# A change to a kernel

A Trainium2 kernel in raw Bass. Each change is traced through the code before it is run; then its result is given, and at the end why.

## The inputs

From the reference program:

~~~python
D_MODEL = 1024
BATCH = 1
SEQ = 128
DEPTH = 2
DEC_BATCH = 1
DEC_SEQ = 512
PAST_LEN = 128
GRID_W = 64
CHUNK = 128
N_MIXERS = 2
N_A = (DEPTH + 1) // 2
N_B = DEPTH // 2
A_HEADS = 4
A_DV = D_MODEL // A_HEADS
A_DK = A_DV // 2
A_IN = 2 * A_HEADS * A_DK + 2 * A_HEADS * A_DV + 4 * A_HEADS
A_FBIAS_LO = 3.0
A_FBIAS_HI = 6.0
B_HEADS = 8
B_DK = D_MODEL // B_HEADS
B_DV = 2 * D_MODEL // B_HEADS
B_IN = 2 * B_HEADS * B_DK + 2 * B_HEADS * B_DV
B_DECAY_BASE = 5.0
ROPE_BASE = 10000.0
D_FF = ((8 * D_MODEL // 3 + 127) // 128) * 128
CONV_W = 3
EPS = 1e-6
kernel_name = 'hybrid_mlstm_retention_diffusion_step'
F32 = jnp.float32
_drawn_inputs = setup_inputs
def setup_inputs(seed: int = 0) -> dict:
    key = jax.random.key(seed)
    ks = jax.random.split(key, 32)
    nrm = lambda k, shape, s: jax.random.normal(k, shape, F32) * s
    f_bias = jnp.linspace(A_FBIAS_LO, A_FBIAS_HI, A_HEADS, dtype=F32)
    b_gate = nrm(ks[10], (N_A, 4, A_HEADS), 0.1)
    b_gate = b_gate.at[:, 1].add(f_bias).at[:, 3].add(f_bias)
    decay = B_DECAY_BASE + jnp.arange(B_HEADS, dtype=F32) + nrm(ks[14], (N_B, 2, B_HEADS), 0.1)
    return {
        'x_prompt': nrm(ks[0], (BATCH, SEQ, D_MODEL), 1.0),
        'x_sample': nrm(ks[1], (DEC_BATCH, DEC_SEQ, D_MODEL), 1.0),
        'state_mlstm_C': nrm(ks[2], (DEC_BATCH, N_A, 2, A_HEADS, A_DK, A_DV), 0.5),
        'state_mlstm_n': nrm(ks[3], (DEC_BATCH, N_A, 2, A_HEADS, A_DK), 0.5),
        'state_mlstm_m': nrm(ks[4], (DEC_BATCH, N_A, 2, A_HEADS), 1.0),
        'state_ret_S': nrm(ks[5], (DEC_BATCH, N_B, 2, B_HEADS, B_DK, B_DV), 1.0),
        'c': nrm(ks[6], (DEC_BATCH, D_MODEL), 1.0),
        'c_ctx': nrm(ks[7], (D_MODEL,), 1.0),
        'norm_gain': 1.0 + nrm(ks[8], (DEPTH, 4, D_MODEL), 0.02),
        'ada_w': nrm(ks[9], (DEPTH, D_MODEL, 6 * D_MODEL), 0.5 * D_MODEL ** -0.5),
        'ada_b': nrm(ks[11], (DEPTH, 6 * D_MODEL), 0.1),
        'ml_w_in': nrm(ks[12], (N_A, D_MODEL, A_IN), D_MODEL ** -0.5),
        'ml_b_gate': b_gate,
        'ml_norm': 1.0 + nrm(ks[13], (N_A, A_HEADS, A_DV), 0.02),
        'ml_w_out': nrm(ks[15], (N_A, A_HEADS * A_DV, D_MODEL), (A_HEADS * A_DV) ** -0.5),
        'ret_w_in': nrm(ks[16], (N_B, D_MODEL, B_IN), D_MODEL ** -0.5),
        'ret_decay': decay,
        'ret_norm': 1.0 + nrm(ks[17], (N_B, B_HEADS, B_DV), 0.02),
        'ret_w_out': nrm(ks[18], (N_B, B_HEADS * B_DV, D_MODEL), (B_HEADS * B_DV) ** -0.5),
        'ffn_w_up': nrm(ks[19], (DEPTH, D_MODEL, 2 * D_FF), D_MODEL ** -0.5),
        'ffn_conv': nrm(ks[20], (DEPTH, CONV_W, 2 * D_FF), 0.5),
        'ffn_conv_b': nrm(ks[21], (DEPTH, 2 * D_FF), 0.02),
        'ffn_w_down': nrm(ks[22], (DEPTH, D_FF, D_MODEL), D_FF ** -0.5),
    }
def setup_inputs(seed=0):
    import zlib
    import numpy as np
    out = dict(_drawn_inputs(seed))
    spreads = {}
    factors = {'ml_norm': 7.803, 'ret_norm': 8.0, 'ffn_conv_b': 4.188}
    for name, (base, spread) in spreads.items():
        noise = np.random.default_rng([zlib.crc32(name.encode()), seed]).standard_normal(out[name].shape)
        drawn = base * np.exp(spread * noise) if base else spread * noise
        out[name] = __import__('jax').numpy.asarray(drawn.astype(out[name].dtype))
    for name, factor in factors.items():
        out[name] = (out[name] * factor).astype(out[name].dtype)
    return out
~~~

## The kernel

This version passes the check below. Parts that the changes do not touch are left out, as marked.

~~~python
from contextlib import ExitStack, contextmanager
import math
import numpy as np
import concourse.bass as bass
from concourse import mybir
F32 = mybir.dt.float32
F32R = mybir.dt.float32r
ACT = mybir.ActivationFunctionType
ALU = mybir.AluOpType
ds = bass.ds
P = 128
D_MODEL = 1024
KT = D_MODEL // P
# ... lines 14 to 23 left out
A_HEADS, B_HEADS = 4, 8
# ... lines 25 to 59 left out
def hybrid_step(nc, x_prompt, x_sample, st_C, st_n, st_m, st_S, c_lat, c_ctx, norm_gain, ada_w, ada_b,
# ... lines 61 to 63 left out
    with ExitStack() as ctx:
# ... lines 65 to 94 left out
        h_both = sb("h_both", [P, 2 * KT, TOK], dt=F32R)
# ... lines 96 to 106 left out
        with ExitStack() as place:
            hT = sb("hT", [P, 2 * B_HEADS, TOK], place)
        hT_low = sb("hT_low", [P, 2 * B_HEADS, TOK], mixer, F32R)
# ... lines 110 to 148 left out
        zcol = sb("zcol", [P, 2, B_HEADS], ret_mem)
        cdcol = sb("cdcol", [P, 2, B_HEADS], ret_mem)
        XI = sb("XI", [P, 2, B_HEADS, P], ret_mem)
# ... lines 152 to 155 left out
        sb("turn_hole", [P, 4 * B_HEADS], turn_mem)
# ... lines 157 to 211 left out
        hth_ready, htl_ready = sem("hth_ready"), sem("htl_ready")
# ... lines 213 to 216 left out
        state_in, ds_full, st_ready, state_out = sem("state_in"), sem("ds_full"), sem("st_ready"), sem("state_out")
        ret_state_in = sem("ret_state_in")
        o_full, o_free, var_ready, hstd_ready = sem("o_full"), sem("o_free"), sem("var_ready"), sem("hstd_ready")
        hn_ready, ht_full, h_ready = sem("hn_ready"), sem("ht_full"), sem("h_ready")
# ... lines 221 to 228 left out
        GROUPS = [A_HEADS // 2, B_HEADS // 2]
        HK = [A_HEADS * DK, B_HEADS * DK]
        HV = [A_HEADS * DV, B_HEADS * DV]
# ... lines 232 to 273 left out
        def _(sp):
# ... lines 275 to 354 left out
            for layer in range(DEPTH):
# ... lines 356 to 403 left out
                else:
# ... lines 405 to 435 left out
                    sp.wait_ge(o_full, CH * A_HEADS + B_HEADS)
# ... lines 437 to 478 left out
            sp.wait_ge(state_out, 16 * (4 * A_HEADS + 2 * B_HEADS))
            sp.wait_ge(m_out, 32)
        @block.gpsimd
        def _(pool):
# ... lines 483 to 527 left out
            for layer in range(DEPTH):
                if layer == 0:
# ... lines 530 to 534 left out
                    with nc.allow_non_contiguous_dma(reason="a few gate columns and biases"):
                        gw = ml_w_in[0, :, 2 * HK[0] + 2 * HV[0]:].rearrange("(k p) m -> p k m", p=P)
                        for d in range(2):
                            for kind in range(2):
                                s = (2 * d + kind) * A_HEADS
                                pool.dma_start(wg[:, :, kind, 32 * d:32 * d + A_HEADS],
                                               gw[:, :, s:s + A_HEADS]).then_inc(ml_in, 16)
                                at = 64 * kind + 32 * d
                                pool.dma_start(gbias[at:at + A_HEADS, 0:1],
                                               ml_b_gate[0, 2 * d + kind, :].unsqueeze(1)).then_inc(ml_in, 16)
                            pool.dma_start(m0col[32 * d:32 * d + A_HEADS, :],
# ... lines 546 to 572 left out
                    with nc.allow_non_contiguous_dma(reason="one number a partition"):
                        for d in range(2):
                            pool.dma_start(new_m[0, 0, d, :].unsqueeze(1), m0col[32 * d:32 * d + A_HEADS, :]
                                           ).then_inc(m_out, 16)
                    for h in range(A_HEADS):
# ... lines 578 to 594 left out
                if layer == 1:
                    pool.wait_ge(state_out, 64 * A_HEADS + 32 * B_HEADS)
# ... lines 597 to 599 left out
        def _(a):
# ... lines 601 to 653 left out
            def high_h(k, heads):
                a.wait_ge(h_ready, heads)
                a.activation(h_both[:, k, :], hT[:, k, :], ACT.Copy).then_inc(hth_ready, 1)
# ... lines 657 to 679 left out
            def ada_row_out(part):
                if part in P_EARLY:
                    a.wait_ge(early_made[1], KT // 2 * part)
                elif part == P_OUT:
                    a.wait_ge(early_made[1], KT // 2 * part)
                elif part == P_GAP:
# ... lines 686 to 690 left out
                elif part == P_TURN:
# ... lines 692 to 760 left out
            for layer in range(DEPTH):
# ... lines 762 to 793 left out
                        if first and t == 3:
                            ada_row_out(P_EARLY[0])
                        if t == CH - 1:
                            high_unit(0, 2)
                    if first:
                        ada_row_out(P_EARLY[1])
                    if after:
                        after()
                def evac_gate(t):
                    s = pj(t // 2)
                    if t == 0:
                        a.wait_ge(h_ready, gaten.now())
                        gaten.add(2)
                    a.activation(gt[:, t, :].rearrange("p (b t) -> p b t", b=2), PJ[:, s, :, 0:HALF],
                                 ACT.Sigmoid if layer == 0 else ACT.Silu).then_inc(pj_free[s], 1)
                def head_std():
                    hd.add()
                    a.wait_ge(var_ready, hd.now())
                    a.activation(hstd[:, :], mv[:, :, 1], ACT.Sqrt, bias=eps[:, 0:1]).then_inc(hstd_ready, 1)
                if layer == 0:
                    for g in range(GROUPS[0]):
                        evac_qkv(g == 0)
                        if g == 0:
                            a.wait_ge(rowT_full, 1)
                            a.activation(eqcol[:, :, :].rearrange("p c r -> p (c r)"), AT[:, 3, 0:CH * 64], ACT.Exp
                                         ).then_inc(bcol_ready, 1)
                        for hh in range(2):
                            h = 2 * g + hh
                            a.wait_ge(arg_ready, h + 1)
                            a.activation(W[:, :, :, :].rearrange("p d c l -> p (d c l)"),
                                         W[:, :, :, :].rearrange("p d c l -> p (d c l)"), ACT.Exp)
                            for d in range(2):
                                bc = chunks(2 * d)
                                for c in range(1, CH):
                                    a.activation(winter[:, d, c - 1, :], bc[:, c, :], ACT.Exp,
                                                 bias=bound[:, d, 1, c:c + 1])
                            a.activation(wsdec[:, :, :, :], bound[:, :, 2:4, :], ACT.Exp).then_inc(exp_ready, 1)
                            evac_gate(3 * hh)
                            a.wait_ge(exp_ready, h + 1)
                            a.wait_ge(score_full, h + 1)
                            for d in range(2):
                                for c in range(CH):
                                    ins = a.activation(kz[d][:, c, :], chunks(2)[:, c, :], ACT.Copy,
                                                       scale=wsdec[:, d, 0, c:c + 1])
                            ins.then_inc(kz_ready, 1)
                            if hh == 0:
                                high_unit(1, 3)
                                evac_gate(1)
                            a.wait_ge(out_staged, h + 1)
                            for d in range(2):
                                a.dma_start(new_C[0, 0, d, h], Cout[:, d, 0:DV]).then_inc(state_out, 16)
                                with nc.allow_non_contiguous_dma(reason="one number a partition"):
                                    a.dma_start(new_n[0, 0, d, h, :].unsqueeze(1), Cout[:, d, DV:DV + 1]).then_inc(state_out, 16)
                            head_std()
                            if g + 1 < GROUPS[0]:
                                high_unit(hh, hh)
                            if hh == 0:
                                evac_gate(2)
                    a.wait_ge(state_out, 64 * A_HEADS)
                    high_to(1)
                    for k in range(2 * A_HEADS - 2):
                        high_h(k, A_HEADS - 1)
                else:
                    scn_h, stg = Tally(), Tally()
                    scn_h.n, stg.n = A_HEADS, A_HEADS
                    def ret_group(g, last, after=None, led=False):
                        evac_qkv(after=after, led=led)
                        for hh in range(2):
                            a.wait_ge(score_full, scn_h.add())
                            for d in range(2):
                                a.dma_start(Sst[:, d, 0, :], st_S[0, 0, d, ds(g * 2 + hh, 1)].rearrange(
                                    "a k v -> (a k) v")).then_inc(ret_state_in, 16)
                            for d in range(2):
                                ins = a.activation(kz[d][:, :, :], chunks(2), ACT.Copy,
                                                   scale=zcol[:, d, ds(g * 2 + hh, 1)])
                            ins.then_inc(kz_ready, 1)
                            if hh == 0:
# ... lines 871 to 886 stand in the diff
                            head_std()
                            if not last:
                                high_unit(hh, hh)
                            elif hh == 0:
                                high_unit(2, 0)
                            if hh == 0:
                                evac_gate(2)
                    ret_group(0, False, ret_tables, True)
                    with loop(a, GROUPS[1] - 2, pjn=(pjn, 18), f0=(free[0], 9), f1=(free[1], 9), **per(4, 4, CH, CH),
                              gate=(gaten, 2), hd=(hd, 2), sc=(scn_h, 2), stg=(stg, 2),
                              **{f"l{s}": (landed[s], (2, 2, 1, 1)[s]) for s in range(SLOTS)}) as g:
                        ret_group(g + 1, False)
                    ret_group(GROUPS[1] - 1, True)
                a.wait_ge(h_ready, A_HEADS + layer * B_HEADS)
                a.dma_start(xT[:, :, :], x_saved_dram).then_inc(x_back, 16)
                gap = 2 * layer
                if layer == 0:
                    landed[0].add()
                    for k in range(2 * A_HEADS - 2, 2 * A_HEADS):
                        high_h(k, A_HEADS)
                    high_to(2)
                    for m in range(OUT0_FULL):
                        s = pj(0)
                        for b in range(2):
                            square_y(0, 2 * m + b, PJ[:, s, b, 0:HALF])
                        a.activation(uT[:, m, :].rearrange("p (b t) -> p b t", b=2), PJ[:, s, :, 0:HALF], ACT.Copy
                                     ).then_inc(pj_free[s], 1)
                    a.wait_ge(htl_ready, KT)
                    high_to(3)
                    for t in range(2 * OUT0_HALF):
                        b, m = t // OUT0_HALF, OUT0_FULL + t % OUT0_HALF
                        i = t - OUT0_HALF
                        if i >= 0:
                            step_of_half(0, i)
                        y_half(0, 2 * OUT0_FULL + t, m, b, pj(m // 2))
                        if i == 2:
                            high_weights(0)
                        if i == 3:
                            ada_row_out(P_OUT)
                    step_of_half(0, OUT0_HALF)
                    second_half(0, lambda: high_weights(1))
                else:
                    for k in range(2 * B_HEADS - 2, 2 * B_HEADS):
                        high_h(k, A_HEADS + B_HEADS)
                    for u in range(2 * KT):
                        if u < len(OUT1_SLOT):
                            a.wait_ge(made[OUT1_SLOT[u]], outs[OUT1_SLOT[u]].add())
                        else:
                            a.wait_ge(early_made[u % 2], (OUT1_N + u) // 2 + 1)
                        pjn.add()
                        s = (pjn.n - 1) % 2
                        free[s].add()
                        if u == KT - 1:
                            y_half(2, u, u % KT, u // KT, s)
                        if u + 2 < 2 * KT:
                            high_out1(u + 2)
                        elif u + 2 == 2 * KT:
                            high_weights(0)
                        if u != KT - 1:
                            y_half(2, u, u % KT, u // KT, s)
                        if u == KT:
                            ada_row_out(P_TURN)
                        if u >= KT - 1:
                            step_of_half(2, u - KT + 1)
                    second_half(2, lambda: high_weights(1))
                def up_pair(t, tile, s_in, led=False, early=False):
                    if early:
                        high_weights(s_in, back=-2)
                    for b in range(2):
                        if led:
                            a.wait_ge(made[s_in], outs[s_in].add())
                            taps_done = lead_taps, 2 * layer + 1
                        else:
                            s = pj(s_in)
                            taps_done = pj_free[s], free[s].now()
                        a.activation(conv[:, b, :].rearrange("p (b t) -> p b t", b=2),
                                     lead_more[b] if led else PJ[:, s, :, 0:HALF],
                                     ACT.Identity, scale=cols[:, ds(t + (COL_CONV + (layer * 3 + 1) * 2 * FT + b * FT), 1)],
                                     bias=cols[:, ds(t + (COL_CONVB + layer * 2 * FT + b * FT), 1)]).then_inc(conv_begun, 1)
# ... lines 966 to 968 left out
                        elif not early:
# ... lines 970 to 980 left out
                for kind, turns, first in FFN:
# ... lines 982 to 992 left out
                    elif first == 0:
# ... lines 994 to 997 left out
                    else:
# ... lines 999 to 1001 left out
                        for n in range(1, DOWN_HALF):
# ... lines 1003 to 1007 left out
                            if n != KT:
                                if n + 2 < DOWN_HALF:
                                    high_weights(j, DOWN_WIDE)
                                elif n + 2 == DOWN_HALF and layer == 0:
# ... lines 1012 to 1030 left out
        def _(v):
# ... lines 1032 to 1072 left out
            def split_half(gap, b, first, last):
                layer, sub = ((0, 1), (1, 0), (1, 1))[gap]
                for n in range(first, last):
# ... lines 1076 to 1104 left out
            def low_h(k):
                v.wait_ge(hth_ready, [0, 2 * A_HEADS][layer] + k + 1)
                low = h_both[:, KT + k, :] if layer == 0 else hT_low[:, k, :]
                v.tensor_tensor(low, hT[:, k, :], h_both[:, k, :].bitcast(F32), ALU.subtract).then_inc(htl_ready, 1)
# ... lines 1109 to 1169 left out
            for layer in range(DEPTH):
# ... lines 1171 to 1231 left out
                def ret_tables():
                    B = B_HEADS
# ... lines 1234 to 1248 left out
                def ret_diagonal():
                    v.wait_ge(ret_exp, 3)
                    link(v.tensor_tensor(Dm[:, :, :], Dm[:, :, :], ident.unsqueeze(1).to_broadcast([P, B_HEADS, P]), ALU.add))
                norm_col = [COL_MLN, COL_RETN][layer]
                def head_tail(tile, hh, col, gates, from_psum, split_next, turning=()):
# ... lines 1254 to 1265 left out
                    for k in turning:
                        low_h(k)
# ... lines 1268 to 1280 left out
                if layer == 0:
                    for h in range(A_HEADS):
# ... lines 1283 to 1304 left out
                                v.tensor_scalar(bound[:, d, 1, 2:CH], bc[:, 1:CH - 1, edge], -1.0, None, ALU.mult)
                                v.tensor_scalar(bound[:, d, 1, 1:2], m0, -1.0, None, ALU.mult)
                                ins = v.memset(bound[:, d, 1, 0:1], 0.0)
                            else:
                                v.tensor_scalar(bound[:, d, 1, 1:CH - 1], bc[:, 2:CH, edge], -1.0, None, ALU.mult)
                                v.tensor_scalar(bound[:, d, 1, CH - 1:CH], m0, -1.0, None, ALU.mult)
                                ins = v.memset(bound[:, d, 1, 0:1], 0.0)
                        link(ins)
                        for d in range(2):
                            r = 32 * d + h
                            v.tensor_tensor(bound[:, d, 2, :], bcol[:, :, r], bound[:, d, 0, :], ALU.add)
                            ins = v.tensor_tensor(bound[:, d, 3, :], bound[:, d, 0, :], bound[:, d, 1, :], ALU.add)
                        ins.then_inc(arg_ready, 1)
                        v.wait_ge(exp_ready, h + 1)
                        v.wait_ge(score_full, h + 1)
                        for d in range(2):
                            ins = v.tensor_tensor(W[:, d, :, :], W[:, d, :, :], chunks(0), ALU.mult)
                        ins.then_inc(p_ready, 1)
                        v.wait_ge(state_in, 64 * (h + 1))
                        if h > 0:
                            v.wait_ge(state_out, 64 * h)
                        for d in range(2):
                            v.wait_ge(ds_full, 2 * h + d + 1)
                            ins = v.tensor_copy(Cout[:, d, :], AT[:, 0, 0:DV + 1])
                            if d == 1:
                                ins.then_inc(out_staged, 1)
                            for n in range(1, 4):
                                c = n if d == 0 else CH - n
                                ins = (v.scalar_tensor_tensor(Cst[:, d, n, :], Cst[:, d, n - 1, :],
                                                            wsdec[:, d, 1, c:c + 1], AT[:, n, 0:DV + 1],
                                                            ALU.mult, ALU.add))
                                if n < 3:
                                    link(ins)
                            ins.then_inc(st_ready, 1)
                        if hh == 0:
                            low_unit(1)
                        for c in range(CH):
                            b = 2 * (c % 2)
                            v.wait_ge(o_full, CH * h + c + 1)
                            den = AT[:, b:b + 2, DV]
                            link(v.scalar_tensor_tensor(dn[:, :], den, -1.0, eqcol[:, c, h:h + 33:32], ALU.mult, ALU.max))
                            link(v.tensor_tensor(dn[:, :], den, dn[:, :], ALU.max))
                            link(v.reciprocal(dn[:, :], dn[:, :]))
                            link(v.tensor_scalar(hn[:, c, :], AT[:, b, 0:DV], dn[:, 0:1], None, ALU.mult))
                            v.scalar_tensor_tensor(hn[:, c, :], AT[:, b + 1, 0:DV], dn[:, 1:2], hn[:, c, :],
                                                   ALU.mult, ALU.add).then_inc(o_free, 1)
                            v.wait_ge(o_free, CH * h + c + 1)
                            ins = v.bn_stats(stats[:, c, :], hn[:, c, :])
                        link(ins)
                        head_tail(2 * h, hh, norm_col + 2 * h, EVACS_BEFORE_ML + 9 * (h // 2) + 8 + hh, False,
                                  hh if h < A_HEADS - 2 else None, range(2) if h == A_HEADS - 1 else ())
                else:
                    scnt, dcnt, ocnt, gcount, swn = (Tally() for _ in range(5))
                    scnt.n = A_HEADS
                    dcnt.n = 2 * A_HEADS
                    ocnt.n = CH * A_HEADS
                    gcount.n = EVACS_BEFORE_RET
                    sin_n, sout_n = Tally(), Tally()
                    sout_n.n = 64 * A_HEADS
                    def ret_group(g, last, first=False):
                        for s in (2, 3):
                            low_unit(s)
                        if first:
                            ret_tables()
                        v.wait_ge(swap_in, swn.add(64))
                        cos = rope[:, 0:SAMPLE].unsqueeze(1).to_broadcast([P, 4, SAMPLE])
                        sin = rope[:, SAMPLE:].unsqueeze(1).to_broadcast([P, 4, SAMPLE])
                        v.tensor_tensor(swapped[:, :, :], swapped[:, :, :], sin, ALU.mult)
                        link(v.tensor_tensor(qk[:, :, PROMPT:TOK], qk[:, :, PROMPT:TOK], cos, ALU.mult))
                        v.tensor_tensor(qk[:, :, PROMPT:TOK], qk[:, :, PROMPT:TOK], swapped[:, :, :],
                                        ALU.add).then_inc(rope_ready, 1)
                        low_unit(0)
                        for hh in range(2):
                            head = g * 2 + hh
                            hd.add()
                            if first and hh == 0:
                                ret_diagonal()
                            v.wait_ge(score_full, scnt.add())
                            v.tensor_tensor(Pm[:, :, :], chunks(0), Dm[:, ds(head, 1), :].to_broadcast([P, CH, P]),
                                            ALU.mult).then_inc(p_ready, 1)
                            v.wait_ge(ds_full, dcnt.add())
                            v.wait_ge(ret_state_in, sin_n.add(32))
                            v.wait_ge(state_out, sout_n.now())
                            sout_n.add(32)
                            for d in range(2):
                                ins = v.tensor_copy(Sout[:, d, :], ATf[:, d * 1024:d * 1024 + DV])
                            ins.then_inc(out_staged, 1)
                            for n in range(1, 4):
                                for d in range(2):
                                    at = d * 1024 + n * DV
                                    ins = v.scalar_tensor_tensor(Sst[:, d, n, :], Sst[:, d, n - 1, :],
                                                                 cdcol[:, d, ds(head, 1)],
                                                                 ATf[:, at:at + DV], ALU.mult, ALU.add)
                                if n < 3:
                                    link(ins)
                            ins.then_inc(st_ready, 1)
# ... lines 1401 to 1410 stand in the diff
                                ins = v.bn_stats(stats[:, c, :], ATf[:, c * DV:(c + 1) * DV])
                            link(ins)
                            gcount.add(8 if hh == 0 else 1)
                            head_tail(g * 4 + 2 * hh, hh, g * 4 + (norm_col + 2 * hh), gcount.now(), True,
                                      (2 if hh == 0 else None) if last else hh, range(8, 10) if last and hh == 1 else ())
                    ret_group(0, False, True)
                    with loop(v, GROUPS[1] - 2, own=(own, 9), hd=(hd, 2), sc=(scnt, 2), dc=(dcnt, 2), oc=(ocnt, 2),
                              gc=(gcount, 9), sw=(swn, 64), si=(sin_n, 64), so=(sout_n, 64), h0=(highs[0], 3),
                              h1=(highs[1], 3)) as g:
                        ret_group(g + 1, False)
                    ret_group(GROUPS[1] - 1, True)
                    pjn.add(18 * GROUPS[1] - 2)
                    for s in range(SLOTS):
                        outs[s].add(GROUPS[1] * (4, 4, CH, CH)[s])
                if layer == 0:
                    low_to(1)
                    for k in range(2, 2 * A_HEADS):
                        low_h(k)
                    low_to(2)
                    low_to(3)
                    v.wait_ge(x_back, 16)
                    for i in range(OUT0_HALF + 1):
                        if i == 4:
                            v.wait_ge(made[2], outs[2].now(-4))
                            low_weights(0)
                        step_of_half(0, i)
                    def parameters():
                        modulate(P_OUT)
                        pre_factor(1, 0)
                        low_weights(1)
                    second_half(0, parameters)
                    modulate(P_GAP)
                    post_factor(1, 0)
                    pjn.add(OUT0_FULL + 2 * OUT0_HALF)
                    outs[0].add(OUT0_FULL)
                    for s in range(1, SLOTS):
                        outs[s].add(4)
                    for s in (2, 3):
                        outs[s].add()
                else:
                    for k in range(10, 2 * B_HEADS):
                        low_h(k)
                    for u in range(2 * KT):
                        if u + 2 < 2 * KT:
                            low_out1(u + 2)
                        if u == KT - 1:
                            v.wait_ge(x_back, 32)
                        if u == KT + 2:
                            modulate(P_TURN)
                            pre_factor(1, 1)
                            post_factor(1, 1)
                        if u == 2 * KT - 2:
                            low_weights(0)
                        if u >= KT - 1:
                            step_of_half(2, u - KT + 1)
                    second_half(2, lambda: low_weights(1))
                    pjn.add(2 * KT)
                    for s in range(SLOTS):
                        outs[s].add(OUT1_SLOT.count(s))
                def taps(t, b, led=False):
                    if led:
                        src, done = lead_more[b], lead_taps
                    else:
                        s = pjn.n % 2
                        pjn.add()
                        src, done = PJ[:, s, :, 0:HALF], pj_free[s]
                    v.wait_ge(conv_begun, cvn.add())
                    pieces = ((0, 0, 1, PROMPT), (0, PROMPT, (HALF - PROMPT) // GRID_W, GRID_W),
                              (1, 0, HALF // GRID_W, GRID_W))
                    for tap in (0, 2):
                        scalar = cols[:, ds(t + (COL_CONV + (layer * 3 + tap) * 2 * FT + b * FT), 1)]
                        for bank, lo, n, w in pieces:
                            z = src[:, bank, lo:lo + n * w].rearrange("p (r w) -> p r w", w=w)
                            o = conv[:, b, bank * HALF + lo:bank * HALF + lo + n * w].rearrange("p (r w) -> p r w", w=w)
                            o, z = (o[:, :, 1:w], z[:, :, 0:w - 1]) if tap == 0 else (o[:, :, 0:w - 1], z[:, :, 1:w])
                            ins = v.scalar_tensor_tensor(o, z, scalar, o, ALU.mult, ALU.add)
                        if tap == 0:
                            link(ins)
# ... lines 1489 to 1509 left out
                v.wait_ge(state_out, 64 * A_HEADS + layer * 32 * B_HEADS)
# ... lines 1511 to 1559 left out
        def _(pe):
# ... lines 1561 to 1745 left out
            for layer in range(DEPTH):
# ... lines 1747 to 1768 left out
                def project_piece(s, m, ks, slot=0):
                    for k in ks:
                        for n, (w, x) in enumerate(((w_high[slot], u_high), (w_high[slot], u_low), (ring_low[slot], u_high))):
                            for b in range(2):
                                ins = pe.matmul(PJ[:, s, b, 0:HALF], w[:, k * 256 + m * P:k * 256 + (m + 1) * P],
                                                x[:, k, b * HALF:(b + 1) * HALF],
                                                start=(k == 0 and n == 0), stop=(k == KT - 1 and n == 2))
                    if ks[-1] == KT - 1:
                        ins.then_inc(made[slot], 1)
                def turn_in_gate():
                    split_unit(1)
                    s = pj_slot()
                    project_piece(s, 0, range(0, KT - 2), 1)
                    turn_back()
                    project_piece(s, 0, range(KT - 2, KT), 1)
# ... lines 1784 to 1854 left out
                if layer == 0:
# ... lines 1856 to 1858 left out
                    for g in range(GROUPS[0]):
                        last = g == GROUPS[0] - 1
# ... lines 1861 to 1866 left out
                            pe.wait_ge(mod_ready, P_EARLY[1] + 1)
                        for hh in range(2):
                            h = 2 * g + hh
                            if h == 0:
                                pe.wait_ge(mlc_in, 16)
                            pe.wait_ge(h_ready, h)
                            for d in range(2):
                                sel = mlc[0:64, (2 + 4 * d + h) * P:(3 + 4 * d + h) * P]
                                pe.matmul(ATf[:, 1024 * d:1024 * d + 512], sel, rM[:, 0:512], start=True, stop=True)
                                ins = pe.matmul(ATf[:, 1024 * d + 512:1024 * d + TOK + 1], sel, rM[:, 512:TOK + 1],
                                                start=True, stop=True)
                            ins.then_inc(bc_full, 1)
                            gate(3 * hh)
                            pe.wait_ge(exp_ready, h + 1)
                            scores(hh)
                            in_pieces = not (hh == 1 and last)
                            if in_pieces:
                                if hh == 1:
                                    split_unit(0)
                                piece_slot = pj_slot()
                                project_piece(piece_slot, 1 - hh, range(0, 4))
                            else:
                                out_ahead((0, (0, 1, 2)))
                            pe.wait_ge(p_ready, h + 1)
                            pe.wait_ge(kz_ready, h + 1)
                            pe.wait_ge(ml_zero, 5)
                            for d in range(2):
                                if d == 1 and in_pieces:
                                    project_piece(piece_slot, 1 - hh, range(4, 6))
                                elif d == 1:
                                    out_ahead((0, (3, 4)))
                                pe.wait_ge(st_ready, 2 * h + d)
                                for n in range(4):
                                    c = n if d == 0 or n == 0 else CH - n
                                    ins = pe.matmul(AT[:, n, 0:DV + 1], kz[d][:, c, :], vt[:, c, hh, :], start=True, stop=True)
                                ins.then_inc(ds_full, 1)
                            if in_pieces:
                                project_piece(piece_slot, 1 - hh, range(6, KT))
                            else:
                                out_ahead((0, (5,)), (1, (0,)))
                            pe.wait_ge(st_ready, 2 * h + 2)
                            pe.wait_ge(qz_ready, 2 * h + 2)
                            for c in range(CH):
                                if c >= 2:
                                    pe.wait_ge(o_free, CH * h + c - 1)
                                for d in range(2):
                                    o = AT[:, 2 * (c % 2) + d, 0:DV + 1]
                                    ins = pe.matmul(o, W[:, d, c, :], vt[:, c, hh, :], start=True, stop=(c == 0))
                                    if c:
                                        ins = pe.matmul(o, qz[d][:, c - 1, :], Cst[:, d, c - 1 if d == 0 else CH - 1 - c, :],
                                                        start=False, stop=True)
                                ins.then_inc(o_full, 1)
                            if hh == 0:
                                turn_in_gate()
                            elif not last:
                                q_tile(1)
                            else:
                                out_ahead((1, (1, 2, 3, 4, 5)))
                            if hh == 1:
                                turn_back()
                else:
                    split_unit(0)
                    full[1].add()
                    lead_pair(1, w_high[0], ring_low[0], (0, P), 256, 0, None, more=ring_low[1])
                    hrn.n = scn.n = A_HEADS
                    stc.n, qzn.n = 2 * A_HEADS, 2 * A_HEADS
                    pe.wait_ge(ml_zero, 6)
                    def ret_group(last, led=False):
                        kv(None, led)
                        pe.wait_ge(rope_ready, ron.add())
                        for hh in range(2):
                            pe.wait_ge(h_ready, hrn.now())
                            hrn.add()
                            scores(hh)
                            gate_slot = None
                            if hh == 0:
                                gate(0)
                            elif not last:
# ... lines 1945 to 1951 stand in the diff
                                for n in range(4):
                                    c = n if d == 0 or n == 0 else CH - n
                                    at = d * 1024 + n * DV
                                    ins = pe.matmul(ATf[:, at:at + DV], kz[d][:, c, :], vt[:, c, hh, 0:DV],
                                                    start=True, stop=True)
                            ins.then_inc(ds_full, 1)
                            if hh == 0:
                                gate(1)
# ... lines 1960 to 1966 stand in the diff
                                o = ATf[:, c * DV:(c + 1) * DV]
                                ins = pe.matmul(o, Pm[:, c, :], vt[:, c, hh, 0:DV], start=True, stop=(c == 0))
                                if c:
                                    for d in range(2):
                                        ins = pe.matmul(o, qz[d][:, c - 1, :], Sst[:, d, c - 1 if d == 0 else CH - 1 - c, :],
                                                        start=False, stop=(d == 1))
                            ins.then_inc(o_full, 1)
                            if hh == 0:
                                turn_in_gate()
                            elif not last:
                                q_tile(1)
                            else:
                                out_ahead_split((0, range(8)), (1, range(6)))
                            if hh == 1:
                                turn_back()
                    ret_group(False, True)
                    with loop(pe, GROUPS[1] - 2, pjn=(pjn, 18), f0=(free[0], 9), f1=(free[1], 9), h=(hrn, 2), sc=(scn, 2),
                              st=(stc, 2), qz=(qzn, 4), hn=(hnn, 2), ro=(ron, 1), sp0=(splits[0], 3), sp1=(splits[1], 3),
                              **per(2, 2, 1, 1)):
                        ret_group(False)
                    ret_group(True)
                    out_ahead_split((1, range(6, 8)), (0, range(8, 10)), (1, range(8, 10)))
                if layer == 0:
                    pe.wait_ge(h_ready, A_HEADS)
                    out_ahead((0, range(KT - 2, KT)), (1, range(KT - 2, KT)))
                    late = 2 * KT
                    def gap_step(k):
                        nonlocal late
                        if GAP_FROM[k] == "hT":
                            early_step(late, P_GAP, k)
                            late += 1
                        else:
                            n = 0 if GAP_FROM[k] == "turn0" else 1
                            ada_step(P_GAP, k, 2 + n, turn[n])
                    for t in range(2 * OUT0_HALF):
                        b, m = t // OUT0_HALF, OUT0_FULL + t % OUT0_HALF
                        j = m // 2
                        if b == 0 and m % 2 == 0:
                            split_unit(j)
                        def before(k):
                            if t == 0:
                                pe.wait_ge(htl_ready, k + 1)
                            if t == OUT0_HALF and k == 5:
                                y_stat(0, 0)
                            if t == OUT0_HALF + 4 and k == KT - 1:
                                x_stat_first(0)
                            if t == 2 * OUT0_HALF - 1 and k == KT - 2:
                                y_stat(0, 1)
                            if t == 2 * OUT0_HALF - 1 and k == KT - 1:
                                y_stat_more(0)
                        half_tile(OUT0_HIGH[j], ring_low[j], KT, (m % 2) * P, 2 * P, h_both[:, 0:KT, :], h_both[:, KT:, :],
                                  pj_slot(), b, before).then_inc(made[j], 1)
                        if 2 <= t < 2 + KT:
                            early_step(late, P_OUT, t - 2)
                            late += 1
                        elif t == 2 + KT:
                            ada_turn(P_OUT)
                            gap_step(0)
                        elif t == 3 + KT:
                            gap_step(1)
                    pe.wait_ge(l_split[0], splits[0].add())
                    lead_pair(0, w_high[0], w_low[0], (0, KT * P), P, 0,
                              lambda k: gap_step(k) if k >= GAP_EARLY else None, lambda: ada_turn(P_GAP), more=w_low[1])
                else:
                    out_ahead_split((0, range(10, 2 * KT)), (1, range(10, 2 * KT)))
                    early_step(TURN_N, P_TURN, 0)
                    for u in range(2, 2 * KT):
                        j, b = u % 2, u // KT
                        if u < len(OUT1_SLOT):
                            split_unit(OUT1_SLOT[u])
                            low, tile_made = ring_low[OUT1_SLOT[u]], made[OUT1_SLOT[u]]
                        else:
                            pe.wait_ge(l_split[j], splits[j].add())
                            low, tile_made = turn_low[j], early_made[j]
                        def before(k):
                            if u == KT and k == 6:
                                y_stat(2, 0)
# ... lines 2044 to 2057 left out
                for kind, turns, first in FFN:
# ... lines 2059 to 2109 left out
                    elif first == 0:
# ... lines 2111 to 2141 left out
_OUTS = [(1, PROMPT, D_MODEL), (1, SAMPLE, D_MODEL), (1, 1, 2, A_HEADS, DK, DV), (1, 1, 2, A_HEADS, DK),
         (1, 1, 2, A_HEADS), (1, 1, 2, B_HEADS, DK, DV)]
def shape_constants():
# ... lines 2145 to 2151 left out
    for d in range(2):
        for h in range(A_HEADS):
# ... lines 2154 to 2187 left out
~~~

## The check

Each version is built for the chip and then run in the instruction-level simulator with its race detector on. The run must end, and the outputs must be finite and agree with the reference within bounds. A version can fail by a data race, a semaphore race, a deadlock, NaN or inf, wrong values, a read of memory that it has not written, or a refusal by the build. The simulator fills memory that was never written with NaN and refuses most reads of bytes that still belong to an earlier tile.

## Change 1, to the kernel above

~~~diff
--- before.py
+++ after.py
@@ -871,16 +871,18 @@
                                 high_unit(1, 3)
                                 evac_gate(0)
                                 evac_gate(1)
+                            elif not last:
+                                evac_gate(3)
                             else:
-                                evac_gate(3)
-                                if last:
-                                    for k in range(4):
-                                        high_h(k, A_HEADS + B_HEADS - 1)
+                                a.wait_ge(ds_full, 2 * A_HEADS + B_HEADS)
+                                for k in range(4):
+                                    high_h(k, A_HEADS + B_HEADS - 1)
                             a.wait_ge(out_staged, stg.add())
                             for d in range(2):
                                 a.dma_start(new_S[0, 0, d, ds(g * 2 + hh, 1)].rearrange("a k v -> (a k) v"),
                                             Sout[:, d, :]).then_inc(state_out, 16)
                             if last and hh == 1:
+                                evac_gate(3)
                                 high_unit(3, 1)
                                 for k in range(4, 2 * B_HEADS - 2):
                                     high_h(k, A_HEADS + B_HEADS - 1)
@@ -1401,10 +1403,10 @@
                             if hh == 0:
                                 low_unit(1)
                             elif last:
-                                for k in range(6):
+                                for k in range(4):
                                     low_h(k)
                                 low_unit(3)
-                                for k in range(6, 8):
+                                for k in range(4, 8):
                                     low_h(k)
                             v.wait_ge(o_full, ocnt.add())
                             for c in range(CH):
@@ -1945,7 +1947,7 @@
                                 gate(3)
                             else:
                                 gate_slot = pj_slot()
-                                project_piece(gate_slot, 1, range(0, 5), 1)
+                                project_piece(gate_slot, 1, range(0, 4), 1)
                             pe.wait_ge(p_ready, scn.add())
                             pe.wait_ge(kz_ready, scn.now())
                             for d in range(2):
@@ -1960,7 +1962,7 @@
                             elif not last:
                                 q_tile(0)
                             else:
-                                project_piece(gate_slot, 1, range(5, KT), 1)
+                                project_piece(gate_slot, 1, range(4, KT), 1)
                             pe.wait_ge(st_ready, stc.add())
                             pe.wait_ge(qz_ready, qzn.add(2))
                             for c in range(CH):
~~~

### Trace

1. Hunks in order.
 - ACT, `ret_group`: for `last and hh == 1`, `evac_gate(3)` moves below the `new_S` DMAs. `high_h(0..3)` now follow a new wait `ds_full >= 2 * A_HEADS + B_HEADS`. Touches `ds_full`, `h_both[:, 0:4]`, `hT`, `hth_ready`, `PJ`, `gt`, `pj_free`.
 - DVE: `low_h` split 6+2 becomes 4+4 around `low_unit(3)`. Touches `hT_low`, `htl_ready`, `ring_low[3]`.
 - PE: the first gate piece is `range(0, 4)` instead of `range(0, 5)`. Touches `PJ[gate_slot]`, `u_high`, `u_low`.
 - PE: the second piece is `range(4, KT)`, i.e. k = 4..7.

2. ACT control flow. With `last` false and hh = 1, the branch `elif not last: evac_gate(3)` gives the same sequence as before, both for group 0 and for the looped groups 1 and 2. With `last` true and hh = 0, the first branch runs unchanged. Only group 3, hh = 1 (head 7) changes. It is traced once, outside the `loop`, so the constant in the wait needs no loop register.

3. The value in the new wait. Layer 0 increments `ds_full` inside `for d in range(2)`, so 4 heads give 8. In layer 1 the increment stands after the d loop, once a head: head 0 gives 9, head 3 gives 12, head 7 gives 16. DVE starts `dcnt.n = 2 * A_HEADS` and adds one a head, also reaching 16 at head 7. The new constant is 2*4 + 8 = 16. Only PE increments are printed, and they come from one in-order matmul stream, so 16 can be met only by head 7's last state matmul. A second waiting engine changes nothing in the count.

4. Can that wait block forever? PE reaches the increment after `h_ready` (hrn 11), scores, `pj_slot()`, the first piece, `p_ready` and `kz_ready`. ACT has already issued `ins.then_inc(kz_ready, 1)` for head 7 before the new wait. `p_ready` comes from DVE after `score_full`; DVE does not wait there for `hth_ready` or for gate 3. `pj_slot()` takes a `PJ` buffer for gate 3; the gate tiles before it were evacuated by `evac_gate(0)`, `evac_gate(1)` and, at the end of hh = 0, `evac_gate(2)`. All three precede head 7 on ACT. No cycle arises.

5. Now the delayed evacuation. ACT waits `out_staged` first. DVE gives it after `ds_full` 16, `ret_state_in` and the earlier `state_out`. The `ret_state_in` DMAs for this head were issued by ACT before its kz activations, and the earlier `state_out` ones in preceding heads. Neither needs gate 3. PE meanwhile runs `project_piece(gate_slot, 1, range(4, KT), 1)` with `made[1]` incremented, since `ks[-1] == KT - 1`. That meets the wait inside `pj`. PE then needs `st_ready` and `qz_ready`; `st_ready` comes from DVE before any `low_h`. The line that makes `qz_ready` is left out.

6. Is a `pj_free` increment needed earlier than it now comes? PE's next use of `PJ` after gate 3 is `out_ahead_split((0, range(8)), (1, range(6)))`, behind the `o_full` increment. ACT reaches `evac_gate(3)` without `o_full`, so the slot is eventually freed. DVE's `head_tail` takes `gcount.now()` as its gate count; it stands after the `o_full` wait, and ACT's `evac_gate(3)` does not depend on it. `head_std()` still follows the evacuation.

7. Accumulation over the split. k = 0..3 then k = 4..7 go to one `PJ[:, s, b, 0:HALF]`, with `start` only at k = 0, n = 0 and `stop` at k = 7, n = 2. The state matmuls in between write `ATf`, with their own starts. The Trainium skill's PSUM page says a first matmul clears bits only in its own bank and quadrants; `ATf` and `PJ` are distinct tensors, so the partial sum stays. Every k occurs exactly once.

8. The early overwrite. Formerly `high_h(0..3)` followed `evac_gate(3)`, so all of gate 3's matmuls had finished. Now they may write `h_both[:, 0:4, :]` while PE still reads `u_high[:, 4:8]`, `u_low[:, 4:8]`, `w_high[1]` and `ring_low[1]`. Does `h_both` share bytes with `u_high` or `u_low`? The definitions are left out. If they are its two halves in tile order, `high_h(k)` for k = 0..3 hits `u_high[:, 0:4]`, read only by the first piece. That piece precedes the head-7 state matmuls; the Trainium skill's TensorE page says matmuls complete in program order, so `ds_full` 16 covers those reads. If they are separate, there is no conflict. Writes to tiles 4..13 still follow `evac_gate(3)`, hence the last read of tiles 4..7 of either operand.

9. Are the sources ready? `high_h(0..3)` waits `h_ready` 11 and reads tiles of heads 0 and 1, complete long before. PE already waited 11 for head 7's scores.

10. DVE's lows. `low_h(k)` in layer 1 waits `hth_ready` 8 + k + 1. ACT's order is 0..3, then 4..13, then 14 and 15: low 0 needs 9, low 3 needs 12, low 4 needs 13. Each increment comes from the matching k. `low_h(0..3)` can now run during the second gate piece, writing `hT_low[:, 0:4]`. That tensor is allocated right after the `place` scope of `hT`, with equal shape, so likely over the same bytes. The subtraction then is in place at equal indices, and ACT's read of `hT[:, k]` precedes it through `hth_ready`. The second piece reads `u_*`, `w_high[1]` and `ring_low[1]`; the attention matmuls that follow could already overlap these lows before the change.

11. DVE order 0..3, `low_unit(3)`, 4..7 against ACT order high 0..3, `evac_gate(3)`, `high_unit(3, 1)`, high 4..13. `low_unit(3)` needs `high_unit(3, 1)`, which precedes high 4 on ACT. The new order matches ACT's more closely than the old one, where low 4 and 5 waited beyond it. k = 0..7 are all covered, then 8 and 9 in `head_tail`, and 10..15 later, so `htl_ready` keeps its tile order.

12. Does `high_unit(3, 1)` overwrite `w_high[1]` under the second piece? It still stands after `evac_gate(3)`, whose `made[1]` wait closes that read. The `PJ` and `outs` tallies advance in the same sequence, since `high_h` touches none of them.

13. Weighing. No printed dependency closes a cycle, and the semaphore totals agree. The riskiest new access is ACT's write of `h_both[:, 0:4, :]` under the unfinished gate 3. It is closed by `a.wait_ge(ds_full, 2 * A_HEADS + B_HEADS)` together with `range(0, 4)` on PE. What remains is an unprinted layout of `h_both` or a hidden waiter that took `hth_ready` to mean gate 3 was finished; that would show as a data race. The forecast is a pass.

Verdict before the run: it passes the check (chance of passing: 87 in 100).

### Result

The version passed the check. It also gave the right result on a Trainium2 chip.

## Why change 1 passed

A near version failed with a data race:

~~~text
RaceCondition: Single-core race (core 0)
WRITE(h_both) without proper synchronization with prior op READ(h_both) which is PE instruction #8011, but this WRITE is only synchronized with PE instructions through #8006.
Prior Instruction I-11856 :  PE Matmult out=[dt.float32@PJ_set+1024:[[2048, 128], [1, 320]]] in=[dt.float32r@h_both_set:[[10240, 128], [1, 320]], dt.float32r@ring_low1_set+128:[[2048, 128], [1, 128]]] start_tensor_calc=False stop_tensor_calc=False tile_size=(128, 128) tile_position=(0, 0) 
[cut]
~~~

From that version to this one:

~~~diff
--- before.py
+++ after.py
@@ -875,4 +875,5 @@
                                 evac_gate(3)
                             else:
+                                a.wait_ge(ds_full, 2 * A_HEADS + B_HEADS)
                                 for k in range(4):
                                     high_h(k, A_HEADS + B_HEADS - 1)
@@ -882,9 +883,7 @@
                                             Sout[:, d, :]).then_inc(state_out, 16)
                             if last and hh == 1:
-                                for k in range(4, 8):
-                                    high_h(k, A_HEADS + B_HEADS - 1)
                                 evac_gate(3)
                                 high_unit(3, 1)
-                                for k in range(8, 2 * B_HEADS - 2):
+                                for k in range(4, 2 * B_HEADS - 2):
                                     high_h(k, A_HEADS + B_HEADS - 1)
                             head_std()
@@ -1386,7 +1385,4 @@
                             v.tensor_tensor(Pm[:, :, :], chunks(0), Dm[:, ds(head, 1), :].to_broadcast([P, CH, P]),
                                             ALU.mult).then_inc(p_ready, 1)
-                            if last and hh == 1:
-                                for k in range(4):
-                                    low_h(k)
                             v.wait_ge(ds_full, dcnt.add())
                             v.wait_ge(ret_state_in, sin_n.add(32))
@@ -1408,8 +1404,8 @@
                                 low_unit(1)
                             elif last:
-                                for k in range(4, 6):
+                                for k in range(4):
                                     low_h(k)
                                 low_unit(3)
-                                for k in range(6, 8):
+                                for k in range(4, 8):
                                     low_h(k)
                             v.wait_ge(o_full, ocnt.add())
~~~

The risk is that `high_h(0..3)` now writes `h_both[:, 0:4, :]` before `evac_gate(3)`, while gate 3 may still be reading its projection input. On PE, `project_piece(gate_slot, 1, range(0, 4), 1)` precedes head 7's state matmuls, the last of which carries `ds_full` to 2*4 + 8 = 16. The tensor engine page says matmuls complete in program order, so ACT's `a.wait_ge(ds_full, 2 * A_HEADS + B_HEADS)` covers every read of tiles 0..3. The second piece reads tiles 4..7, and `high_h(4)` onward stays behind `evac_gate(3)`.

The near version had no such wait. Its message names a PE read of `h_both_set` at offset 0 with `ring_low1_set+128` into `PJ_set+1024`. That is k = 0, m = 1, the third product (n = 2), b = 0, in `PJ` slot 1. The unsynchronised WRITE is likely ACT's `high_h(0)`. The piece's k = 0 matmuls run n = 0, 1, 2 over two b, so the named one is the fifth. #8006 is then likely the last `scores` matmul, which ACT had awaited through `score_full`.

The near version also ran `high_h(4..7)` before `evac_gate(3)`, exposed to the second piece. That pair was not reported, and it was not run alone. The deciding order comes from the code and the tensor engine page, and the message confirms the shared bytes.

The trace in hindsight. The forecast was right. Step 8 decided it: the new wait together with `range(0, 4)` covers the reads of tiles 0..3, and `evac_gate(3)` covers the rest. Step 3's recount gives 8 after layer 0, 9 at head 0 and 16 at head 7. Step 8 left open whether `h_both` holds the projection input; the near message settles that its offset 0 is read by the gate matmul with k = 0. Step 5 rested on the left-out `qz_ready` line, step 10 on the likely overlap of `hT` and `hT_low`, and step 12 on the left-out body of `high_unit`. The pass and the correct chip result leave no sign of trouble there.

To carry over. When writes into a buffer are moved ahead of the evacuation that used to prove its readers finished, check tile by tile which matmuls still read it, and that the replacing wait covers the last of those reads, as an increment carried by that matmul or by a later matmul on the same PE queue does.
